# A change to a kernel

A Trainium2 kernel in raw Bass. Each change is traced through the code before it is run; then its result is given, and at the end why.

## The inputs

From the reference program:

~~~python
D_MODEL = 1024
BATCH = 1
SEQ = 1024
DEPTH = 2
N_A = DEPTH // 2
N_B = DEPTH - N_A
HEAD_DIM = 64
N_MAIN_HEADS = 12
D_MAIN = N_MAIN_HEADS * HEAD_DIM
N_MEM_HEADS = 4
D_MEMH = N_MEM_HEADS * HEAD_DIM
D_MIX = D_MAIN + D_MEMH
MEM_LEN = 256
D_DECAY_LORA = 64
D_AAA_LORA = 64
D_GATE_LORA = 160
D_SHIFT = 3 * D_MAIN + D_DECAY_LORA + D_AAA_LORA + D_GATE_LORA
D_IN_A = D_SHIFT + D_MEMH
D_IN_B = 2 * D_MAIN + D_MEMH
D_KV = 2 * D_MAIN + N_MAIN_HEADS
D_FF = 256 * (-(-8 * D_MODEL // (3 * 256)))
BLOCK_Q = 128
RMS_EPS = 1e-6
GN_EPS = 64e-5
ATTN_SCALE = HEAD_DIM ** -0.5
NEG_INF = -1e30
kernel_name = "rwkv7_fox_yoco_memory_hybrid"
_drawn_inputs = setup_inputs
def setup_inputs(seed: int = 0) -> dict:
    key = jax.random.key(seed)
    ks = iter(jax.random.split(key, 40))
    f32 = jnp.float32
    def nrm(shape, scale):
        return jax.random.normal(next(ks), shape, f32) * scale
    def gain(shape):
        return 1.0 + nrm(shape, 0.02)
    d = D_MODEL
    return {
        "x": nrm((BATCH, SEQ, d), 1.0),
        "mem": nrm((BATCH, MEM_LEN, d), 1.0),
        "mix_norm": gain((DEPTH, d)),
        "w_out": nrm((DEPTH, D_MIX, d), 0.5 * D_MIX ** -0.5),
        "mem_norm": gain((DEPTH, d)),
        "w_mem_kv": nrm((DEPTH, d, 2 * D_MEMH), d ** -0.5),
        "mem_q_gain": gain((DEPTH, HEAD_DIM)),
        "mem_k_gain": gain((DEPTH, HEAD_DIM)),
        "ffn_norm": gain((DEPTH, d)),
        "w_gate_up": nrm((DEPTH, d, 2 * D_FF), d ** -0.5),
        "w_down": nrm((DEPTH, D_FF, d), 0.5 * D_FF ** -0.5),
        "a_w_in": nrm((N_A, d, D_IN_A), d ** -0.5),
        "a_mu": jax.random.uniform(next(ks), (N_A, D_SHIFT), f32),
        "a_w0": nrm((N_A, D_MAIN), 0.5),
        "a_w_up": nrm((N_A, D_DECAY_LORA, D_MAIN), 0.1),
        "a_a0": nrm((N_A, D_MAIN), 0.5),
        "a_a_up": nrm((N_A, D_AAA_LORA, D_MAIN), 0.5 * D_AAA_LORA ** -0.5),
        "a_g_up": nrm((N_A, D_GATE_LORA, D_MAIN), D_GATE_LORA ** -0.5),
        "a_k_k": 0.85 + nrm((N_A, D_MAIN), 0.05),
        "a_k_a": 1.0 + nrm((N_A, D_MAIN), 0.05),
        "a_r_k": nrm((N_A, N_MAIN_HEADS, HEAD_DIM), 0.1),
        "a_lnx_g": gain((N_A, D_MAIN)),
        "a_lnx_b": nrm((N_A, D_MAIN), 0.02),
        "kv_norm": gain((d,)),
        "w_kv": nrm((d, D_KV), d ** -0.5),
        "b_f": 2.0 + nrm((N_MAIN_HEADS,), 0.5),
        "k_gain": gain((HEAD_DIM,)),
        "b_w_in": nrm((N_B, d, D_IN_B), d ** -0.5),
        "b_q_gain": gain((N_B, HEAD_DIM)),
    }
def setup_inputs(seed=0):
    import zlib
    import numpy as np
    out = dict(_drawn_inputs(seed))
    spreads = {}
    factors = {'mix_norm': 5.516,
     'mem_norm': 27.988,
     'mem_q_gain': 27.265,
     'mem_k_gain': 28.731,
     'ffn_norm': 20.93,
     'a_k_k': 64.0,
     'a_k_a': 3.89,
     'a_lnx_g': 64.0,
     'a_lnx_b': 64.0,
     'kv_norm': 50.464,
     'k_gain': 155.452,
     'b_q_gain': 51.049,
     'a_w0': 2.811,
     'a_w_up': 3.545,
     'b_f': 9.479}
    for name, (base, spread) in spreads.items():
        noise = np.random.default_rng([zlib.crc32(name.encode()), seed]).standard_normal(out[name].shape)
        drawn = base * np.exp(spread * noise) if base else spread * noise
        out[name] = __import__('jax').numpy.asarray(drawn.astype(out[name].dtype))
    for name, factor in factors.items():
        out[name] = (out[name] * factor).astype(out[name].dtype)
    return out
~~~

## The kernel

This version passes the check below. Parts that the changes do not touch are left out, as marked.

~~~python
from contextlib import ExitStack
from collections import namedtuple
import math
import numpy as np
import concourse.bass as bass
from concourse import mybir
ALU = mybir.AluOpType
ACT = mybir.ActivationFunctionType
F32 = mybir.dt.float32
F32R = mybir.dt.float32r
AX_X = mybir.AxisListType.X
P = 128
D = 1024
KT = D // P
T = 1024
TT = T // P
HALF = 512
M = 256
HD = 64
D_MAIN = 768
PAIRS = D_MAIN // P
MEM_PAIRS = 2
D_FF = 2816
FT = D_FF // P
# ... lines 25 to 28 left out
C = 64
# ... lines 30 to 39 left out
LEVELS = 5
# ... lines 41 to 43 left out
def shape_constants():
# ... lines 45 to 67 left out
    place, at = {}, 0
    for k, v in out.items():
        place[k] = (at, at + v.shape[1])
        at += v.shape[1]
    return np.concatenate(list(out.values()), 1), place
class Program:
# ... lines 74 to 93 left out
        self.vector_link = self.sem("vector_link")
# ... lines 95 to 104 left out
    def linker(self, engine, semaphore):
        done = [0]
        def link(instruction):
            done[0] += 1
            instruction.then_inc(semaphore, 1)
            engine.wait_ge(semaphore, done[0])
        return link
    def sb(self, ctx, name, shape, dt=F32, side="left"):
        return ctx.enter_context(self.nc.sbuf_tensor(name, shape, dt, side=side))
    def strip(self, w, row0, tiles, col0, cols=P):
        return (w[row0:row0 + tiles * P, col0:col0 + cols].rearrange("(k p) c -> p k c", p=P), tiles, cols)
    def list_units(self):
        i = self.ins
        self.strips, self.units, self.block_at = [], [], []
# ... lines 119 to 149 left out
        for l in range(2):
# ... lines 151 to 161 left out
            for f in range(FT):
                gate, up = (self.strip(i["w_gate_up"][l], 0, KT, o + f * P) for o in (0, D_FF))
# ... lines 164 to 175 left out
        for u, _ in self.block_at:
# ... lines 177 to 186 left out
        src, tiles, cols, _ = self.strips[s]
# ... lines 188 to 201 left out
        _, tiles, cols, _ = self.strips[s]
# ... lines 203 to 240 left out
    def early_sums(self, dve, u, parts=(0, 1)):
        unit, before = self.units[u], self.units[u - 1]
        a11, _, s2, s1, _, _, a22 = (self.block_source(unit.first + i) for i in range(7))
# ... lines 244 to 253 left out
        _, _, s2, _, s3, s4, a22 = (self.block_source(unit.first + i) for i in range(7))
# ... lines 255 to 268 left out
    def plain_gemm(self, pe, u, banks, operand, kind="fm", width=T, before_k=None):
# ... lines 270 to 272 left out
        mm = None
        tiles = sum(unit.sizes)
        n = min(width, HALF)
        parts = width // n
# ... lines 277 to 302 left out
    def halves(self, hi, lo, width=T):
# ... lines 304 to 323 left out
            self.ps = ctx.enter_context(nc.psum_tensor("ps", [P, 8, HALF], F32))
# ... lines 325 to 375 left out
    def const(self, name):
        a, b = self.place[name]
        return self.k[:, a:b]
    def mask_ht(self, name):
        return self.const(name).rearrange("p (a b c) -> p a b c", a=1, b=1).broadcast_to([P, 2, 2, C])
    def phase_load(self):
        nc, ins, ps = self.nc, self.ins, self.ps
        with ExitStack() as scope:
# ... lines 384 to 451 left out
            def _(dve):
                link = self.linker(dve, self.vector_link)
# ... lines 454 to 482 left out
                nc.tensor.transpose(ps[:, 4, 0:rows], stage[0:rows, :], self.const("ident")[0:rows, 0:rows]).then_inc(params_turned, 1)
# ... lines 484 to 505 left out
        nc, ps = self.nc, self.ps
# ... lines 507 to 528 left out
        return before if i in (0, 2) else None
# ... lines 530 to 551 left out
    def norm_and_gemm(self, block, name, plan, work, gain):
        nc, ps = self.nc, self.ps
        sq, rms, scaled, evac = (work[n] for n in ("sq", "rms", "scaled", "evac"))
# ... lines 555 to 564 left out
        stored = [sem(f"stored{r}") for r in range(3)]
# ... lines 566 to 577 left out
        before = lambda i, kind: kinds[:i].count(kind)
# ... lines 579 to 773 left out
        def _(act):
            link = self.linker(act, soft)
            self.norm_act(act, gain, sq)
            for i, (kind, c) in enumerate(plan[:taken]):
# ... lines 778 to 812 left out
                if i in heads:
                    act.wait_ge(head_sums, j + 1)
                    nc.scalar.activation(sq[:, j % 2, 0:w], self.bank2(3)[:, 0:w], ACT.Sqrt, scale=1.0 / HD,
                                         bias=self.const("rms_eps")).then_inc(head_root, 1)
# ... lines 817 to 824 left out
        def _(dve):
            link = self.linker(dve, self.vector_link)
# ... lines 827 to 829 left out
            for i, (kind, c) in enumerate(plan[:taken]):
# ... lines 831 to 847 left out
                if i >= 3 and kind not in ("shift", "vt"):
                    dve.wait_ge(stored[i % 3], 16 * (i // 3))
                if kind == "shift":
                    mu = self.param("mu", c) if c < 20 else self.param("mu_last")
                    j = before(i, "shift")
                    nc.vector.tensor_tensor(scaled[:, j % 2, :], u, rms[:], ALU.mult).then_inc(self.psum_free, 1)
                    dve.wait_ge(self.psum_free, i + 1)
                    dve.wait_ge(shifted, j + 1)
                    nc.vector.scalar_tensor_tensor(
                        out=out[:, 1:T], in0=scaled[:, j % 2, 0:T - 1], scalar=mu, in1=out[:, 1:T], op0=ALU.mult, op1=ALU.add).then_inc(formed, 1)
# ... lines 858 to 864 left out
                elif kind == "vt":
# ... lines 866 to 868 left out
                    nc.vector.tensor_tensor(scaled[:, j % 2, :], u, rms[:], ALU.mult).then_inc(self.psum_free, 1)
# ... lines 870 to 927 left out
                        mm = nc.tensor.transpose(ps[:, 6 + t // 4, (t % 4) * P:(t % 4 + 1) * P], scaled[:, j % 2, t * P:(t + 1) * P], self.const("ident"))
# ... lines 929 to 944 left out
    def bank2(self, slot):
        return self.ps[:, 2 * slot:2 * slot + 2, :].rearrange("p b c -> p (b c)")
    def phase_project(self):
        nc, ps, X, st, bh, bl, tokens = self.nc, self.ps, self.X, self.st, self.bh, self.bl, self.tokens
        u0, end = self.first["proj"], self.first["out1"]
        N = len(PROJ_PAIRS)
# ... lines 951 to 974 left out
        with ExitStack() as ctx:
            self.phase_begins("proj")
            sg = self.sem
# ... lines 978 to 981 left out
            snapped, summed, scaled = sg("snapped"), sg("summed"), sg("scaled")
            head_sq, head_sums, head_root, head_rn, head_out = (sg("head_" + n) for n in ("sq", "sums", "root", "rn", "out"))
            v_turned, v_out, gate_out = sg("v_turned"), sg("v_out"), sg("gate_out")
            stored = [[sg(f"stored{r}_{i}") for i in range(2)] for r in range(2)]
# ... lines 986 to 988 left out
            def _(sp):
                def store(p, i):
# ... lines 991 to 998 left out
                    sp.dma_start(two(dst), out(p, i)).then_inc(stored[p % 2][i] if p < N else self.gates_kept, 16)
                def first_operands():
# ... lines 1001 to 1003 left out
                    for r in range(2):
                        for i in range(2):
                            sp.wait_ge(stored[r][i], 16 * len(range(r or 2, max(wanted) + 1, 2)))
# ... lines 1007 to 1027 left out
                for r in range(2):
                    for i in range(2):
                        sp.wait_ge(stored[r][i], 16 * len(range(r or 2, N, 2)))
# ... lines 1031 to 1038 left out
            def _(act):
# ... lines 1040 to 1047 left out
                def square_head(j):
                    p, i = heads[j]
                    act.wait_ge(scaled, scale_no(p, i))
# ... lines 1051 to 1053 left out
                def root_head(j):
                    act.wait_ge(head_sums, j + 1)
                    nc.scalar.activation(head_work(j), ps[:, 6:8, :], ACT.Sqrt, scale=1.0 / HD, bias=self.const("rms_eps")).then_inc(head_root, 1)
                def open_gate(p, i):
                    act.wait_ge(scaled, scale_no(p, i))
# ... lines 1059 to 1080 left out
                nc.scalar.activation(tokens[:, 0, :], tokens[:, 1, :], ACT.Sqrt, scale=1.0 / D, bias=self.const("rms_eps")).then_inc(self.root, 1)
# ... lines 1082 to 1092 left out
                for p in range(1, N + 1):
# ... lines 1094 to 1102 left out
                    if p > 1:
                        act.wait_ge(self.block_done, j + 1)
                        if p > 2:
                            act.wait_ge(stored[p % 2][0], 16 * ((p - 1) // 2))
# ... lines 1107 to 1119 left out
                    if p > 1:
                        act.wait_ge(self.block_done, j + 4)
                        if p > 2:
                            act.wait_ge(stored[p % 2][1], 16 * ((p - 1) // 2))
# ... lines 1124 to 1157 left out
            def _(dve):
# ... lines 1159 to 1166 left out
                def scale(p, i):
# ... lines 1168 to 1173 left out
                    tt(out(p, i), out(p, i), rms, ALU.mult).then_inc(scaled, 1)
# ... lines 1175 to 1205 left out
                nc.vector.tensor_copy(tokens[:, 0, :], ps[:, 6, 0:TT]).then_inc(sums_joined, 1)
                dve.wait_ge(sums_joined, 1)
                tt(tokens[:, 1, :], tokens[:, 0, :], ps[:, 6, TT:2 * TT], ALU.add).then_inc(sums_joined, 1)
# ... lines 1209 to 1252 left out
            def _(pe):
# ... lines 1254 to 1270 left out
                def column_sums(at, semaphore):
                    for t in range(TT):
                        tokens_at = slice(t * P, (t + 1) * P)
                        parts = (acc[:, tokens_at], square[:, tokens_at], kept_flat[t // 4][:, (t % 4) * P:(t % 4 + 1) * P])
# ... lines 1275 to 1297 left out
                def turn_values(p):
                    pe.wait_ge(scaled, scale_no(p, 1))
# ... lines 1300 to 1342 left out
    def phase_rwkv(self):
        nc, ins, ps = self.nc, self.ins, self.ps
        STEPS = T // 256
        S = PAIRS * STEPS
        NC = T // C
        with ExitStack() as ctx:
# ... lines 1349 to 1380 left out
            mem_in, gates_in = sem("mem_in"), sem("gates_in")
# ... lines 1382 to 1401 left out
            last = len(self.a_plan) - 1
# ... lines 1403 to 1405 left out
            ident = self.const("ident")
# ... lines 1407 to 1414 left out
            place = lambda s, l: (s + 1) % STEPS * LEVELS + l - 1
# ... lines 1416 to 1433 left out
            def _(sp):
# ... lines 1435 to 1455 left out
                sp.wait_ge(mem_in, 3 * 16 * MEM_PAIRS)
            @block.tensor
            def _(pe):
                mmul = nc.tensor.matmul
                def side_product(bank, parts, semaphore):
# ... lines 1461 to 1528 left out
                def norm_spread(p, j):
                    pe.wait_ge(gn_rn, p + 1)
                    last = p == PAIRS - 1
# ... lines 1532 to 1537 left out
                    spread_half(j, 6 + j if last else 7, small_gn[:, 1, :]).then_inc(gn_bc, 1)
# ... lines 1539 to 1703 left out
            def _(act):
# ... lines 1705 to 1810 left out
                nc.scalar.activation(y[:, 1, :], y[:, 0, :], ACT.Copy, scale=self.param("one_minus_mu", strip)).then_inc(strip_kept, 1)
# ... lines 1812 to 1830 left out
            def _(pool):
                def roots(buffer, done):
                    nc.gpsimd.tensor_tensor(buffer[:, 1, :], buffer[:, 0, :], self.const("minus_half"), ALU.pow).then_inc(done, 1)
                link = self.linker(pool, pool_link)
# ... lines 1835 to 1894 left out
            def _(dve):
                link = self.linker(dve, self.vector_link)
                tt, stt, ts = nc.vector.tensor_tensor, nc.vector.scalar_tensor_tensor, nc.vector.tensor_scalar
                def prepare(p, stage, j=0):
# ... lines 1899 to 1909 left out
                    elif stage == "k":
                        dve.wait_ge(rate_done, p + 1)
                        dve.wait_ge(kk_used, 2 * p + 2)
                        link(tt(kp, kp, tmp[:], ALU.mult))
# ... lines 1914 to 1916 left out
                    elif stage == "b_decay":
                        dve.wait_ge(cum_ready, p + 1)
                        dve.wait_ge(rate_done, p + 1)
                        link(tt(ap, ap, cum[:], ALU.mult))
# ... lines 1921 to 1937 left out
                def group_norm(p, stage, j=0):
# ... lines 1939 to 1945 left out
                    elif stage == "bonus":
                        dve.wait_ge(gn_formed, 2 * p + 2)
                        link(tt(yp, yp, bonus[:, p % 3, :], ALU.add))
# ... lines 1949 to 1951 left out
                def side_work(s, l):
                    w, r = window(s), place(s, l)
# ... lines 1954 to 2001 left out
                def tail(o, i):
                    p, q = o // STEPS, o % STEPS
                    four = lambda x: x.rearrange("p (t b) c -> p b t c", t=2)
                    if i == "gh":
# ... lines 2006 to 2008 left out
                        decay = kept(p)[:, 4 * q:4 * q + 4].rearrange("p (t b c) -> p b t c", t=2, c=1).broadcast_to([P, 2, 2, C])
                        tt(four(hmat[:]), pair_banks(4, 4 * C, 0), decay, ALU.mult).then_inc(gh_ready, 1)
# ... lines 2011 to 2037 left out
                dve.wait_ge(self.block_done, self.done(self.first["in_a"] + last))
                tt(y[:, 0, :], self.bank2(strip_bank), self.mix_rms[:], ALU.mult).then_inc(strip_scaled, 1)
                piece(0, 4)
                nc.vector.memset(dec[:, :, 0:1], 1.0)
                link(nc.vector.memset(runs[:], 1.0))
                link(nc.vector.memset(chunks(runs[:])[:, :, 0:1], 0.0))
                dve.wait_ge(strip_kept, 1)
                stt(out=y[:, 1, 1:T], in0=y[:, 0, 0:T - 1], scalar=self.param("mu", strip), in1=y[:, 1, 1:T],
# ... lines 2046 to 2069 left out
                            piece(s + 1, 3)
                        side_work(s, l)
                        if s + 1 < S and l in (1, 5):
                            piece(s + 1, {1: 2, 5: 4}[l])
                        if o >= 0 and l >= 3:
                            tail(o, {3: 0, 4: 2, 5: "y"}[l])
                group_norm(PAIRS - 1, "ms")
                for j in range(2):
                    group_norm(PAIRS - 1, "scale", j)
                group_norm(PAIRS - 1, "bonus")
                group_norm(PAIRS - 1, "out")
        self.phase_over()
    def spread(self, cols, slot, tiles=TT):
        nc, ps = self.nc, self.ps
        for t in range(tiles):
            for h in range(2):
                mm = nc.tensor.matmul(ps[h * HD:(h + 1) * HD, 2 * slot + t // 4, (t % 4) * P:(t % 4 + 1) * P],
                                      cols[:, 2 * t + h:2 * t + h + 1].broadcast_to([P, HD]), self.const("ident"), start=True, stop=True)
        return mm
    def fox_operands(self, b):
        flat = lambda x: x.rearrange("p a c -> p (a c)").bitcast(F32)
        bh = self.bh
        return (flat(bh[:, 3 * b, 0:2, :]), flat(bh[:, 3 * b, 2:4, :]), flat(bh[:, 3 * b + 1, 0:2, :]), flat(bh[:, 3 * b + 1, 2:4, :]),
                bh[:, 3 * b + 2, :, :].rearrange("p (h a) c -> p h (a c)", h=2).bitcast(F32))
    def phase_fox(self):
        nc, ps = self.nc, self.ps
        with ExitStack() as ctx:
            sb = lambda n, shape: self.sb(ctx, f"fox_{n}", shape)
            self.phase_begins("fox")
# ... lines 2099 to 2111 stand in the diff
            units = [(p, t) for p in range(PAIRS) for t in (7, 3, 6, 2, 5, 1, 4, 0)]
            N = len(units)
# ... lines 2114 to 2119 stand in the diff
            def _(sp):
                for p in range(1, PAIRS):
                    b = p % 2
                    if p >= 2:
                        sp.wait_ge(stored, 2 * (p - 1))
                    if p == 2:
                        sp.wait_ge(self.gates_kept, 2 * 16)
                    sp.dma_start(q[b], self.u_dram[p]).then_inc(qk_in, 16)
                    sp.dma_start(k[b], self.kv_dram[p]).then_inc(qk_in, 16)
                    sp.dma_start(decay[b], self.c_dram[2 * p:2 * p + 2, :].partition_broadcast(P)).then_inc(rest_in, 16)
                    sp.dma_start(v[b].rearrange("p a c -> p (a c)"), self.kv_dram[6 + p]).then_inc(rest_in, 16)
                    sp.dma_start(gate[b], self.u_dram[6 + p]).then_inc(rest_in, 16)
                    if p == 1:
                        for s in self.late_loads:
                            self.load_strip(sp, s)
                    sp.wait_ge(qk_in, 32 * p)
                    sp.wait_ge(rest_in, 48 * p)
                self.fetch_mem(sp, 1, 12, mem_in)
# ... lines 2138 to 2152 stand in the diff
                def scores(n):
                    p, t = units[n]
# ... lines 2155 to 2167 stand in the diff
                    if n % TT == 0:
                        rest_wait(pe, p)
                    pe.wait_ge(copied_d, turns(n + 1))
                    pe.wait_ge(copied_a, turns(n + 1))
                    if n % 4 == 0:
# ... lines 2173 to 2192 stand in the diff
                            pe.wait_ge(copied_d, turns(n))
                        else:
                            pe.wait_ge(copied_a, turns(n))
                        for j in range(t + 1):
                            mm = nc.tensor.transpose(ps[:, 4 + h, j * P:(j + 1) * P], prob[:, n % 2, h, j * P:(j + 1) * P], self.const("ident"))
                        mm.then_inc((turned_d, turned_a)[h], 1)
                def spread_shares(g):
                    pe.wait_ge(shared, g + 1)
                    for u in range(8):
                        mm = mmul(ps[hs[u % 2], 7, u // 2 * P:(u // 2 + 1) * P], share[:, g % 2, u:u + 1].broadcast_to([P, HD]),
                                  self.const("ident"), start=True, stop=True)
                    mm.then_inc(spread, 1)
                for i in range(N + 2):
                    if i < N:
                        scores(i)
                    if 1 <= i <= N:
# ... lines 2209 to 2218 stand in the diff
                def turned_copy(n, h):
                    t = units[n][1]
# ... lines 2221 to 2228 stand in the diff
                for i in range(N + 1):
                    for h in range(2):
                        if i >= 1:
# ... lines 2232 to 2298 stand in the diff
        name = f"mem{layer}"
        with ExitStack() as ctx:
            sb = lambda n, shape: self.sb(ctx, f"{name}_{n}", shape)
            self.phase_begins(name)
            sg = self.sem
            MT = M // P
            q, k, v = self.X[:, PAIRS:KT, :], self.mem_k, self.mem_v
            prob, prob_t = sb("prob", [P, 3, 2, M]), sb("prob_t", [P, 2, 2 * MT, P])
            least = sb("least", [P, 2, 2])
            total, share = sb("total", [P, 2, 8]), sb("share", [P, 2, 8])
            scale = sb("scale", [P, 2, HALF])
            scored, lowest, exped = sg("scored"), sg("lowest"), sg("exped")
            turned, copied = sg("turned"), sg("copied")
            shared, spread, scaled, summed, stored = sg("shared"), sg("spread"), sg("scaled"), sg("summed"), sg("stored")
            block = ctx.enter_context(nc.Block())
            refill = range(self.block_upto, self.first_block(self.first["out0"]) + 6) if layer == 0 else range(0)
            loads = self.loads_after(refill.stop) if layer == 0 else []
            units = [(p, t) for p in range(MEM_PAIRS) for t in range(TT)]
            N = len(units)
            hs = (slice(0, HD), slice(HD, P))
            scores = lambda n: ps[:, n % 2 * 2:n % 2 * 2 + 2, 0:M]
            turns = lambda n: ps[:, 4 + n % 2, :]
            outs, shares = ps[:, 6, :], ps[:, 7, :]
            @block.sync
            def _(sp):
                for s in loads:
                    self.load_strip(sp, s)
            @block.gpsimd
            def _(pool):
# ... lines 2328 to 2330 left out
            def _(pe):
                mmul = nc.tensor.matmul
                def score(n):
                    p, t = units[n]
                    if n >= 2:
                        pe.wait_ge(exped, n - 1)
                    for h in range(2):
                        mm = mmul(scores(n)[:, h, :], q[hs[h], p, t * P:(t + 1) * P], k[hs[h], p, :], start=True, stop=True)
                    mm.then_inc(scored, 1)
                def turn(n):
                    pe.wait_ge(exped, n + 1)
                    if n >= 2:
                        pe.wait_ge(copied, n - 1)
                    for h in range(2):
                        for j in range(MT):
                            at = MT * h + j
                            mm = nc.tensor.transpose(turns(n)[:, at * P:(at + 1) * P], prob[:, n % 3, h, j * P:(j + 1) * P], self.const("ident"))
                    mm.then_inc(turned, 1)
                def values(n):
# ... lines 2350 to 2352 left out
                    if n % 4 == 0 and g >= 1:
                        pe.wait_ge(stored, g)
                    for j in range(MT):
                        for h in range(2):
                            mm = mmul(outs[hs[h], n % 4 * P:(n % 4 + 1) * P], v[:, p, j, hs[h]], prob_t[:, n % 2, MT * h + j, :],
# ... lines 2358 to 2360 left out
                def spread_shares(g):
                    pe.wait_ge(shared, g + 1)
                    if g >= 1:
                        pe.wait_ge(scaled, g)
                    for u in range(8):
                        mm = mmul(shares[hs[u % 2], u // 2 * P:(u // 2 + 1) * P], share[:, g % 2, u:u + 1].broadcast_to([P, HD]),
                                  self.const("ident"), start=True, stop=True)
                    mm.then_inc(spread, 1)
                for i in range(N + 2):
                    if i < N:
                        score(i)
                    if 1 <= i <= N:
                        turn(i - 1)
                        if i % 4 == 0:
                            spread_shares(i // 4 - 1)
# ... lines 2376 to 2378 left out
            def _(act):
                for i in range(N + 2):
                    n = i
                    if n < N:
                        act.wait_ge(lowest, n + 1)
# ... lines 2384 to 2387 left out
                        for h in range(2):
                            u = 2 * (n % 4) + h
                            last = nc.scalar.activation(prob[:, n % 3, h, :], scores(n)[:, h, :], ACT.Exp, bias=least[:, n % 2, h:h + 1], scale=-1.0,
                                                        accum_out=total[:, n // 4 % 2, u:u + 1])
                        last.then_inc(exped, 1)
                    if i % 4 == 0 and i >= 4:
                        g = i // 4 - 1
                        act.wait_ge(spread, g + 1)
                        if g >= 2:
                            act.wait_ge(stored, g - 1)
                        nc.scalar.activation(scale[:, g % 2, :], shares, ACT.Copy).then_inc(scaled, 1)
                    if i % 2 == 0 and 2 <= i < 2 + 2 * PAIRS:
                        c = i // 2 - 1
                        nc.scalar.activation(self.hh[:, c, :], self.X[:, c, :], ACT.Copy).then_inc(self.h_hi, 1)
            @block.vector
            def _(dve):
                for i in range(N + 2):
                    n = i
                    if n < N:
                        dve.wait_ge(scored, n + 1)
                        if n >= 2:
                            dve.wait_ge(exped, n - 1)
                        nc.vector.tensor_reduce(least[:, n % 2, :], scores(n), AX_X, ALU.min).then_inc(lowest, 1)
                    n = i - 1
                    if 0 <= n < N and n % 4 == 3:
                        g = n // 4
                        dve.wait_ge(exped, n + 1)
                        if g >= 2:
                            dve.wait_ge(spread, g - 1)
                        nc.vector.reciprocal(share[:, g % 2, :], total[:, g % 2, :]).then_inc(shared, 1)
                    if 0 <= n < N:
                        dve.wait_ge(turned, n + 1)
                        nc.vector.tensor_copy(prob_t[:, n % 2].rearrange("p a c -> p (a c)"), turns(n)).then_inc(copied, 1)
# ... lines 2421 to 2424 left out
                    if i % 4 == 1 and i >= 5:
# ... lines 2426 to 2428 left out
                        dve.wait_ge(scaled, g + 1)
                        nc.vector.tensor_tensor(self.X[:, PAIRS + p, (t - 3) * P:(t + 1) * P], outs, scale[:, g % 2, :], ALU.mult).then_inc(stored, 1)
# ... lines 2431 to 2433 left out
    def phase_out_and_ffn(self, l, scope, kept_scope):
        nc, ps = self.nc, self.ps
        self.st = self.sb(scope, f"stage{l}", [P, HK, HALF])
        acc = self.st[:, 0:2, :].rearrange("p a c -> p (a c)")
        s0 = self.first[f"out{l}"]
        with ExitStack() as ctx:
            self.alloc_h(ctx, f"o{l}")
            sq = self.sb(ctx, f"sq_o{l}", [P, 2, T])
# ... lines 2442 to 2464 left out
            def _(act):
                for k in range(PAIRS, KT):
                    nc.scalar.activation(self.hh[:, k, :], self.X[:, k, :], ACT.Copy).then_inc(self.h_hi, 1)
                for k in range(KT - 1):
# ... lines 2469 to 2473 left out
                    nc.scalar.activation(self.X[:, k, :], self.X[:, k, :], ACT.Copy, scale=self.param(f"ffn_norm{l}", k))
            @block.vector
            def _(dve):
# ... lines 2477 to 2480 left out
                for i in range(KT):
                    dve.wait_ge(self.block_done, self.done(s0 + i))
                    nc.vector.tensor_tensor(self.X[:, i, :], self.X[:, i, :], self.bank2(i % 3), ALU.add).then_inc(self.psum_free, 1)
# ... lines 2484 to 2498 left out
    def phase_ffn(self, l, acc, scope, kept_scope):
        nc, ps, X, st = self.nc, self.ps, self.X, self.st
# ... lines 2501 to 2506 left out
        with ExitStack() as ctx:
            self.bh = self.sb(kept_scope, f"b_hi{l}", [P, 7, HK, HALF], F32R, "right" if l == 0 else "left")
# ... lines 2509 to 2512 left out
            sg = self.sem
            rms_spread, t_formed, t_hi, t_lo = sg("rms_spread"), sg("t_formed"), sg("t_hi"), sg("t_lo")
            snapped, summed, scaled, silu_done = sg("snapped"), sg("summed"), sg("scaled"), sg("silu")
# ... lines 2516 to 2524 left out
            gate = lambda f: X[:, 4 + 2 * (f % 2):6 + 2 * (f % 2), H2]
# ... lines 2526 to 2653 left out
            def _(act):
# ... lines 2655 to 2660 left out
                def silu(f):
                    act.wait_ge(scaled, f + 1)
                    nc.scalar.activation(gate(f), gate(f), ACT.Silu).then_inc(silu_done, 1)
# ... lines 2664 to 2672 left out
                for k in range(KT):
                    if k == 2:
                        nc.scalar.activation(staged(1), X[:, KT - 1, :], ACT.Square).then_inc(self.squared, 1)
                    if k == KT - 1:
                        act.wait_ge(self.strip_kept, 16 * (l + 1))
                        act.wait_ge(self.squared, 1)
                        nc.scalar.activation(X[:, k, :], X[:, k, :], ACT.Copy, scale=self.param(f"ffn_norm{l}", k)).then_inc(self.squared, 1)
# ... lines 2680 to 2682 left out
                nc.scalar.activation(tokens[:, 0, :], ps[:, 6, 0:TT], ACT.Sqrt, scale=1.0 / D, bias=self.const("rms_eps")).then_inc(self.root, 1)
# ... lines 2684 to 2688 left out
                copy(gate(0), ps[:, 0:2, :]).then_inc(snapped, 1)
# ... lines 2690 to 2699 left out
                for f in range(1, FT):
# ... lines 2701 to 2710 left out
                    copy(gate(f)[:, 0, :], ps[:, b, :]).then_inc(snapped, 1)
# ... lines 2712 to 2715 left out
                    copy(gate(f)[:, 1, :], ps[:, b, :]).then_inc(snapped, 1)
# ... lines 2717 to 2772 left out
            def _(dve):
# ... lines 2774 to 2778 left out
                def scale_gate(f):
# ... lines 2780 to 2784 left out
                    tt(gate(f), gate(f), rms, ALU.mult).then_inc(scaled, 1)
                def scale_up(f):
# ... lines 2787 to 2790 left out
                    tt(up(f), up(f), gate(f), ALU.mult).then_inc(act_full, 1)
# ... lines 2792 to 2870 left out
                for f in range(1, FT):
                    j, b = first(f), base(f + 1)
                    last = f == FT - 1
# ... lines 2874 to 2878 left out
                    tt(gate(f)[:, 0, :], gate(f)[:, 0, :], ps[:, b + 2, :], ALU.add).then_inc(summed, 1)
# ... lines 2880 to 2890 left out
                    tt(gate(f)[:, 1, :], gate(f)[:, 1, :], ps[:, b + 1, :], ALU.add).then_inc(summed, 1)
# ... lines 2892 to 3047 left out
    def phase_store(self):
        nc, ps = self.nc, self.ps
        with ExitStack() as ctx:
# ... lines 3051 to 3065 left out
            def _(dve):
                link = self.linker(dve, self.vector_link)
                for t in range(0, TT, 2):
                    dve.wait_ge(turned, t + 1)
                    nc.vector.tensor_copy(xo[:, t, :], self.bank2(t % 4)).then_inc(even_out, 1)
            @block.scalar
            def _(act):
                for t in range(1, TT, 2):
                    act.wait_ge(turned, t + 1)
                    nc.scalar.activation(xo[:, t, :], self.bank2(t % 4), ACT.Copy).then_inc(odd_out, 1)
            @block.sync
            def _(sp):
# ... lines 3078 to 3080 left out
                sp.wait_ge(out_stored, 16 * TT)
# ... lines 3082 to 3084 left out
def kernel(**inputs):
# ... lines 3086 to 3088 left out
    consts, place = shape_constants()
# ... lines 3090 to 3096 left out
    program.place = place
# ... lines 3098 to 3100 left out
~~~

## The check

Each version is built for the chip and then run in the instruction-level simulator with its race detector on. The run must end, and the outputs must be finite and agree with the reference within bounds. A version can fail by a data race, a semaphore race, a deadlock, NaN or inf, wrong values, a read of memory that it has not written, or a refusal by the build. The simulator fills memory that was never written with NaN and refuses most reads of bytes that still belong to an earlier tile.

## Change 1, to the kernel above

~~~diff
--- before.py
+++ after.py
@@ -2099,13 +2099,14 @@
             sg = self.sem
             q, k, v, gate, decay = zip(*(self.fox_operands(b) for b in range(2)))
             v = [x.rearrange("p (a c) -> p a c", a=TT) for x in v]
-            decay_masked = sb("decay_masked", [P, 2, 2, T])
+            future = sb("future", [P, HALF])
+            decay_masked = sb("decay_masked", [P, 3, 2, HALF])
             prob, prob_t = sb("prob", [P, 2, 2, T]), sb("prob_t", [P, 2, 2, TT, P])
             least = sb("least", [P, 2, 2, 2])
             total, share = sb("total", [P, 2, 8]), sb("share", [P, 2, 8])
             scale = sb("scale", [P, 2, HALF])
-            qk_in, rest_in, masked, mem_in = sg("qk_in"), sg("rest_in"), sg("masked"), sg("mem_in")
-            scored, lowest, exped = sg("scored"), sg("lowest"), sg("exped")
+            qk_in, rest_in, masked, mem_in, future_link = sg("qk_in"), sg("rest_in"), sg("masked"), sg("mem_in"), sg("future_link")
+            scored, reduced, exped = sg("scored"), sg("reduced"), sg("exped")
             turned_d, turned_a, copied_d, copied_a = sg("turned_d"), sg("turned_a"), sg("copied_d"), sg("copied_a")
             shared, spread, scaled, summed, stored = sg("shared"), sg("spread"), sg("scaled"), sg("summed"), sg("stored")
             block = ctx.enter_context(nc.Block())
@@ -2114,6 +2115,16 @@
             hs = (slice(0, HD), slice(HD, P))
             wide = lambda n: units[n][1] >= 4
             turns = lambda n: sum(2 if wide(m) else 1 for m in range(n))
+            by_dve = lambda n: {7: 4, 6: 3, 5: 2, 4: 2}[units[n][1]]
+            parts = [(n, a) for n in range(N) for a in range(2 if wide(n) else 1)]
+            part_at = {x: i for i, x in enumerate(parts)}
+            last_part = lambda n: 1 if wide(n) else 0
+            part_keys = lambda n, a: (a * HALF, min((units[n][1] + 1) * P, (a + 1) * HALF))
+            part_bank = lambda n, a, h: ps[:, 2 * h + part_at[n, a] % 2, 0:part_keys(n, a)[1] - part_keys(n, a)[0]]
+            reductions = {x: i + 1 for i, x in enumerate((n, h, a) for n in range(N) for h in range(2) for a in range(2 if wide(n) else 1))}
+            place = lambda n: 3 - n % 4
+            four_tiles = lambda x, n: x.rearrange("p (b s c) -> p s b c", b=2, c=P)[:, 2 * (1 - n // 4 % 2):2 * (1 - n // 4 % 2) + 2]
+            as_tiles = lambda x: x.rearrange("p (s b c) -> p s b c", b=2, c=P)
             def rest_wait(engine, p):
                 engine.wait_ge(rest_in if p else self.fox_rest, 48 * max(p, 1))
             @block.sync
@@ -2138,15 +2149,18 @@
                 sp.wait_ge(mem_in, 3 * 16 * MEM_PAIRS)
             @block.gpsimd
             def _(pool):
-                future = self.const("future")
-                for p in range(PAIRS):
-                    rest_wait(pool, p)
-                    if p >= 2:
-                        pool.wait_ge(lowest, 2 * TT * (p - 1))
-                    for _, t in units[TT * p:TT * (p + 1)]:
-                        at = slice(t * P, (t + 1) * P)
-                        for h in range(2):
-                            nc.gpsimd.tensor_tensor(decay_masked[:, p % 2, h, at], decay[p % 2][:, h, at], future, ALU.add).then_inc(masked, 1)
+                link = self.linker(pool, future_link)
+                nc.gpsimd.memset(future[:, 0:HALF - P], 0.0)
+                link(nc.gpsimd.tensor_copy(future[:, HALF - P:HALF], self.const("future")))
+                for n, (p, t) in enumerate(units):
+                    if n % TT == 0:
+                        rest_wait(pool, p)
+                    lo, hi = part_keys(n, last_part(n))
+                    for h in range(2):
+                        if n >= 3:
+                            pool.wait_ge(reduced, reductions[n - 3, h, last_part(n - 3)])
+                        nc.gpsimd.tensor_tensor(decay_masked[:, n % 3, h, 0:hi - lo], decay[p % 2][:, h, lo:hi],
+                                                future[:, HALF - (hi - lo):HALF], ALU.add).then_inc(masked, 1)
             @block.tensor
             def _(pe):
                 mmul = nc.tensor.matmul
@@ -2155,13 +2169,14 @@
                     b = p % 2
                     if n % TT == 0:
                         pe.wait_ge(qk_in if p else self.fox_first, 32 * max(p, 1))
-                    nk = (t + 1) * P
-                    pe.wait_ge(lowest, 2 * n)
-                    for c in range(0, nk, HALF):
-                        w = min(HALF, nk - c)
+                    for a in range(last_part(n) + 1):
+                        lo, hi = part_keys(n, a)
+                        if part_at[n, a] >= 2:
+                            m, c = parts[part_at[n, a] - 2]
+                            pe.wait_ge(reduced, reductions[m, 1, c])
                         for h in range(2):
-                            mm = mmul(ps[:, 2 * h + c // HALF, 0:w], q[b][hs[h], t * P:(t + 1) * P], k[b][hs[h], c:c + w], start=True, stop=True)
-                    mm.then_inc(scored, 1)
+                            mm = mmul(part_bank(n, a, h), q[b][hs[h], t * P:(t + 1) * P], k[b][hs[h], lo:hi], start=True, stop=True)
+                        mm.then_inc(scored, 1)
                 def values(n):
                     p, t = units[n]
                     b = p % 2
@@ -2173,20 +2188,21 @@
                         pe.wait_ge(stored, n // 4)
                     for j in range(t + 1):
                         for h in range(2):
-                            mm = mmul(ps[hs[h], 6, n % 4 * P:(n % 4 + 1) * P], v[b][:, j, hs[h]], prob_t[:, n % 2, h, j, :], start=(j == 0), stop=(j == t))
+                            mm = mmul(ps[hs[h], 6, place(n) * P:(place(n) + 1) * P], v[b][:, j, hs[h]], prob_t[:, n % 2, h, j, :], start=(j == 0), stop=(j == t))
                     if n % 4 == 3:
                         mm.then_inc(summed, 1)
                 def turn(n, h):
                     p, t = units[n]
                     pe.wait_ge(exped, 2 * n + h + 1)
                     if wide(n):
+                        d = by_dve(n)
                         pe.wait_ge(copied_d, turns(n) + h)
-                        for j in range(4):
+                        for j in range(d):
                             mm = nc.tensor.transpose(ps[:, 4, j * P:(j + 1) * P], prob[:, n % 2, h, j * P:(j + 1) * P], self.const("ident"))
                         mm.then_inc(turned_d, 1)
                         pe.wait_ge(copied_a, turns(n) + h)
-                        for j in range(4, t + 1):
-                            mm = nc.tensor.transpose(ps[:, 5, (j - 4) * P:(j - 3) * P], prob[:, n % 2, h, j * P:(j + 1) * P], self.const("ident"))
+                        for j in range(d, t + 1):
+                            mm = nc.tensor.transpose(ps[:, 5, (j - d) * P:(j - d + 1) * P], prob[:, n % 2, h, j * P:(j + 1) * P], self.const("ident"))
                         mm.then_inc(turned_a, 1)
                     else:
                         if h == 0:
@@ -2209,10 +2225,10 @@
                         turn(i - 1, 0)
                     if i >= 2:
                         values(i - 2)
+                        if i % 4 == 1:
+                            spread_shares(i // 4 - 1)
                     if 1 <= i <= N:
                         turn(i - 1, 1)
-                        if i % 4 == 0:
-                            spread_shares(i // 4 - 1)
             @block.scalar
             def _(act):
                 flat = lambda x: x.rearrange("p a c -> p (a c)")
@@ -2221,8 +2237,9 @@
                     if h == 0 and n >= 2:
                         act.wait_ge(copied_a, turns(n - 1))
                     if wide(n):
+                        d = by_dve(n)
                         act.wait_ge(turned_a, turns(n) + h + 1)
-                        nc.scalar.activation(flat(prob_t[:, n % 2, h, 4:t + 1, :]), ps[:, 5, 0:(t - 3) * P], ACT.Copy).then_inc(copied_a, 1)
+                        nc.scalar.activation(flat(prob_t[:, n % 2, h, d:t + 1, :]), ps[:, 5, 0:(t + 1 - d) * P], ACT.Copy).then_inc(copied_a, 1)
                     elif h == 1:
                         act.wait_ge(turned_a, turns(n) + 1)
                         nc.scalar.activation(flat(prob_t[:, n % 2, h, 0:t + 1, :]), ps[:, 5, 0:(t + 1) * P], ACT.Copy).then_inc(copied_a, 1)
@@ -2232,67 +2249,68 @@
                             turned_copy(i - 1, h)
                         if i < N:
                             n, nk = i, (units[i][1] + 1) * P
-                            act.wait_ge(lowest, 2 * n + h + 1)
+                            act.wait_ge(reduced, reductions[n, h, last_part(n)])
                             if n >= 8 and n % 4 == 0 and h == 0:
                                 act.wait_ge(shared, n // 4 - 1)
-                            u = 2 * (n % 4) + h
+                            u = 2 * place(n) + h
                             nc.scalar.activation(prob[:, n % 2, h, 0:nk], prob[:, n % 2, h, 0:nk], ACT.Exp, bias=least[:, n % 2, h, 1:2], scale=-1.0,
                                                  accum_out=total[:, n // 4 % 2, u:u + 1]).then_inc(exped, 1)
             @block.vector
             def _(dve):
-                link = self.linker(dve, self.vector_link)
                 flat = lambda x: x.rearrange("p a c -> p (a c)")
-                for i in range(N + 3):
-                    n = i - 2
-                    if 0 <= n < N and n % 4 == 3:
-                        p, t = units[n]
-                        dve.wait_ge(spread, n // 4 + 1)
-                        for m in range(4):
-                            last = nc.vector.tensor_tensor(scale[:, n // 4 % 2, m * P:(m + 1) * P], ps[:, 7, m * P:(m + 1) * P],
-                                                           gate[p % 2][:, units[n - 3 + m][1] * P:(units[n - 3 + m][1] + 1) * P], ALU.mult)
-                        last.then_inc(scaled, 1)
-                    n = i
-                    if n < N:
-                        p, t = units[n]
-                        nk = (t + 1) * P
-                        dve.wait_ge(masked, 2 * (n + 1))
-                        dve.wait_ge(scored, n + 1)
-                        if n >= 2:
+                def reduce(n, h):
+                    p, t = units[n]
+                    for a in range(last_part(n) + 1):
+                        lo, hi = part_keys(n, a)
+                        last = a == last_part(n)
+                        dve.wait_ge(scored, part_at[n, a] + 1)
+                        if a == 0 and h == 0 and n >= 2:
                             dve.wait_ge(turned_d, turns(n - 1))
                             dve.wait_ge(turned_a, turns(n - 1))
-                    for h in range(2):
-                        if n < N:
-                            s = self.bank2(h)
-                            if t:
-                                link(nc.vector.tensor_tensor_reduce(
-                                    out=prob[:, n % 2, h, 0:nk - P], in0=s[:, 0:nk - P], in1=decay[p % 2][:, h, 0:nk - P], scale=1.0, scalar=3e38,
-                                    op0=ALU.add, op1=ALU.min, accum_out=least[:, n % 2, h, 0:1]))
-                            nc.vector.tensor_tensor_reduce(
-                                out=prob[:, n % 2, h, nk - P:nk], in0=s[:, nk - P:nk], in1=decay_masked[:, p % 2, h, nk - P:nk], scale=1.0,
-                                scalar=least[:, n % 2, h, 0:1] if t else 3e38, op0=ALU.add, op1=ALU.min,
-                                accum_out=least[:, n % 2, h, 1:2]).then_inc(lowest, 1)
-                        m = n - 1
-                        if 0 <= m < N:
-                            tm = units[m][1]
-                            if wide(m):
-                                dve.wait_ge(turned_d, turns(m) + h + 1)
-                                nc.vector.tensor_copy(flat(prob_t[:, m % 2, h, 0:4, :]), ps[:, 4, :]).then_inc(copied_d, 1)
-                            elif h == 0:
-                                dve.wait_ge(turned_d, turns(m) + 1)
-                                nc.vector.tensor_copy(flat(prob_t[:, m % 2, h, 0:tm + 1, :]), ps[:, 4, 0:(tm + 1) * P]).then_inc(copied_d, 1)
-                    n = i - 1
-                    if 0 <= n < N and n % 4 == 3:
+                        if last:
+                            dve.wait_ge(masked, 2 * n + h + 1)
+                        if a:
+                            dve.wait_ge(reduced, reductions[n, h, 0])
+                        nc.vector.tensor_tensor_reduce(
+                            out=prob[:, n % 2, h, lo:hi], in0=part_bank(n, a, h),
+                            in1=decay_masked[:, n % 3, h, 0:hi - lo] if last else decay[p % 2][:, h, lo:hi], scale=1.0,
+                            scalar=least[:, n % 2, h, 0:1] if a else 3e38, op0=ALU.add, op1=ALU.min,
+                            accum_out=least[:, n % 2, h, 1:2] if last else least[:, n % 2, h, 0:1]).then_inc(reduced, 1)
+                def turned_copy(m, h):
+                    tm = units[m][1]
+                    if wide(m):
+                        d = by_dve(m)
+                        dve.wait_ge(turned_d, turns(m) + h + 1)
+                        nc.vector.tensor_copy(flat(prob_t[:, m % 2, h, 0:d, :]), ps[:, 4, 0:d * P]).then_inc(copied_d, 1)
+                    elif h == 0:
+                        dve.wait_ge(turned_d, turns(m) + 1)
+                        nc.vector.tensor_copy(flat(prob_t[:, m % 2, h, 0:tm + 1, :]), ps[:, 4, 0:(tm + 1) * P]).then_inc(copied_d, 1)
+                def ends_four(n):
+                    return 0 <= n < N and n % 4 == 3
+                for i in range(N + 2):
+                    if i < N:
+                        reduce(i, 0)
+                    if ends_four(i - 1):
+                        n = i - 1
                         dve.wait_ge(exped, 2 * n + 2)
                         nc.vector.reciprocal(share[:, n // 4 % 2, :], total[:, n // 4 % 2, :]).then_inc(shared, 1)
-                    n = i - 2
-                    if 0 <= n < N and n % 4 == 3:
-                        p, t = units[n]
+                    if 1 <= i <= N:
+                        turned_copy(i - 1, 0)
+                    if i < N:
+                        reduce(i, 1)
+                    if ends_four(i - 2):
+                        n = i - 2
+                        p = units[n][0]
+                        dve.wait_ge(spread, n // 4 + 1)
+                        nc.vector.tensor_tensor(as_tiles(scale[:, n // 4 % 2, :]), as_tiles(ps[:, 7, :]), four_tiles(gate[p % 2], n), ALU.mult).then_inc(scaled, 1)
+                    if 1 <= i <= N:
+                        turned_copy(i - 1, 1)
+                    if ends_four(i - 2):
+                        n = i - 2
+                        p = units[n][0]
                         dve.wait_ge(summed, n // 4 + 1)
                         dve.wait_ge(scaled, n // 4 + 1)
-                        for m in range(4):
-                            last = nc.vector.tensor_tensor(self.X[:, p, units[n - 3 + m][1] * P:(units[n - 3 + m][1] + 1) * P], ps[:, 6, m * P:(m + 1) * P],
-                                                           scale[:, n // 4 % 2, m * P:(m + 1) * P], ALU.mult)
-                        last.then_inc(stored, 1)
+                        nc.vector.tensor_tensor(four_tiles(self.X[:, p, :], n), as_tiles(ps[:, 6, :]), as_tiles(scale[:, n // 4 % 2, :]), ALU.mult).then_inc(stored, 1)
         self.phase_over()
     def phase_mem_attention(self, layer):
         nc, ps = self.nc, self.ps
~~~

### Trace

1. Hunks in order.
- Allocation: `future` [P,512] is new (2 KiB), and `decay_masked` goes from [P,2,2,T] (16 KiB) to [P,3,2,512] (12 KiB). `future_link` is new and `lowest` becomes `reduced`.
- Helpers: `parts`, `part_bank`, `reductions`, `place`, `four_tiles`, `as_tiles`, `by_dve`.
- Pool: builds `future`, then writes one masked last part per unit and head into slot n%3.
- PE `scores`: works per part, bank 2h + index%2, with one `scored` per part.
- PE `values`, `turn`: column `place(n)` in bank 6; tiles split at d between banks 4 and 5.
- PE loop: `spread_shares` moves to i%4==1, after `values`.
- ACT: copies from d, waits on `reduced`, uses column `2*place(n)+h` of `total`.
- DVE: `reduce`, `turned_copy`, the reciprocal, scale and output products are reordered, and the up-front wait `dve.wait_ge(masked, 2 * (n + 1))` becomes a wait inside `reduce`.

2. Space and legality. Growth is +2 KiB -4 KiB, so the phase shrinks. The product `as_tiles(ps[:, 7, :])` times `four_tiles(gate[p % 2], n)` has one PSUM input and P plus three free dims; partitions stay in dim 0. Pool touches only SBUF. Nothing illegal appears.

3. Tile order. Is the output placed right? For n=0..3, t=7,3,6,2 and `place` = 3,2,1,0, so columns 0..3 hold t=2,6,3,7. `four_tiles` with n//4%2=0 takes s=2:4; t=4b+s gives, in (s,b) order, 2,6,3,7. For n=4..7, t=5,1,4,0, columns hold 0,4,1,5, and s=0:2 gives 0,4,1,5. Shares use u=2*place+h, and `spread_shares` writes column u//2 on head u%2. The orders agree.

4. Score banks. Parts: n=0 has 0,1; n=1 has 2; n=2 has 3,4; n=3 has 5. Part 2 reuses banks 0 and 2 and waits `reductions[0,1,0]` = 3, the DVE's third `reduced` (order: h0a0, h0a1, h1a0, h1a1). Part 3 waits `reductions[0,1,1]` = 4, and part 4 waits `reductions[1,1,0]` = 6. Each value covers both heads of the old part, since h=0 comes earlier on the DVE. A part of the other parity lies in other banks, so PE writing and DVE reading do not collide.

5. Could those waits lock? `scores(2)` at PE i=2 needs `reduce(1,1)`, which follows `turned_copy(0,0)` on the DVE, which needs `turn(0,0)` at PE i=1. That has been issued. At i=5 the DVE waits `spread` 1 before `turned_copy(4,1)`; PE i=5 runs `values(3)` and `spread_shares(0)` before `turn(4,1)`, and `shared` 1 comes from the DVE at i=4. `values(4)` at PE i=6 needs `stored` 1 from DVE i=5. At the end, i=49 is N+1 and 49%4==1, so group 11 is spread, and the DVE loop also reaches 49. No cycle.

6. Split copies. t=7: 4+4; t=6: 3+4; t=5: 2+4; t=4: 2+3; bank 5 holds at most four tiles. Tile 3 of `prob_t[:, 0]` was DVE's for n=0 and is ACT's for n=2. `values(0)` waits both `copied_d` and `copied_a` and precedes `turn(2,0)` on PE; the Trainium skill's TensorE page says matmuls complete in program order, so ACT's wait on `turned_a` orders the overwrite.

7. `least` and `total`. The a=1 reduction reads `least[..., 0:1]` after `dve.wait_ge(reduced, reductions[n, h, 0])`. Overwriting `least[n%2]` follows `turned_d` at `turns(n - 1)`, which implies `turn(n-2,1)` and so both exps of n-2. `total` is reused after `shared` n//4-1. For bank 7, `shared` g+1 follows the DVE's own wait on `scaled` g, so the old read is finished.

8. Pool. `future` columns 384..511 hold the mask and the rest zero; for t=3 the slice is 0:512, for t=0 it is 384:512, so the diagonal block meets the mask. The memset has no increment of its own, while the wait is on the following copy; GPSIMD is FIFO per core by the Trainium skill, so the copy's increment covers the memset too. Slot n%3 is reused after `reductions[n - 3, h, last_part(n - 3)]`. These bytes are ordered.

9. The removed wait: what else did it carry? Pool calls `rest_wait(pool, p)` before its first masked write of a pair, so the old wait on `masked` ahead of both reductions also told the DVE that `decay[b]` had landed. Now `reduce` has `if last: dve.wait_ge(masked, 2 * n + h + 1)`. For a wide unit, a=0 is not last, and its operand is `decay[p % 2][:, h, lo:hi]`, read directly from the DMA's buffer.

10. Run n=8 (p=1, t=7, h=0, a=0). The DVE waits `scored` at part_at+1 = 13, then `turned_d` and `turned_a` at turns(7) = 11. `scores(8)` waits `qk_in` 32 and bank reuse, not `rest_in`. The turned counts come from `turn(6, ...)`, whose inputs belong to p=0. PE's own rest wait is in `values(8)`, at i=10, later. ACT has none. Pool's wait for p=1 shows only through `masked` 17, which the DVE awaits at a=1, after the a=0 read.

11. Does sync close it? For p=1 it issues q, k, then `sp.dma_start(decay[b], ...).then_inc(rest_in, 16)`. `qk_in` at 32 covers q and k only. The Trainium skill's DMA page says completion is not FIFO per issuing engine and that only the full semaphore count means all data has landed. The later `sp.wait_ge(rest_in, 48 * p)` signals nothing to the DVE. So the write of `decay[1]` and the DVE read of columns 0:512 are unordered.

12. Other pairs. For p=2, n=16 repeats this: the refill of `decay[0]` waits `stored` 2, but the read waits only `qk_in` 64 through PE. For p=0, n=0, PE waits `fox_first`; within this phase `fox_rest` reaches the DVE only with `masked` 1. Where the first pair's loads are issued, and whether anything before the phase waits for them, is left out; pairs 1 to 5 do not depend on that. Head 1 is safe, since (8,0,1) has awaited `masked` 17 by then.

13. Weighing. Tile order, banks, counts and progress all close. The a=0, h=0 reduction of the first unit of each of pairs 1 to 5 reads decay with no path from its DMA's completion. That lack of order exists on every schedule, while stale values or NaN would need the DMA to be late. A data race on `decay` is the likeliest first report.

Verdict before the run: it fails with a data race (chance of passing: 8 in 100).

### Result

The version failed with a data race.

~~~text
RaceCondition: Single-core race (core 0)
READ(b_hi0) without proper synchronization with prior op WRITE(b_hi0) that updates fox_rest_in to 16, but this READ only waited on fox_rest_in >= 0 since its last clear or decrement (12 increments before that are not counted). The prior op is SDMA packets on HWDGE queue of SP (qSPDynamicHW) engines 0,1,2,3,4,5,6,7,8,9,10,11,12,13,14,15 (#377 on engine 0).
Prior Instruction I-23971 :  SP DMACopy out=[dt.float32@b_hi0_set+10240:[[14336, 128], [1, 2048]]] in=[dt.float32@c_dram_set+2048:[[0, 128], [1, 2048]]] queue=qSPDynamicHW mode=Copy oob_is_err=True cce_op=AluOpType.bypass single_packet=False ant_dge_precooked=True  update:S[fox_rest_in]+=16
Current Instruction I-26279 : DVE TENSOR_TENSOR_REDUCE_ADD_MIN wait:S[fox_turned_a]>=11 out=[dt.float32@fox_prob_set:[[4096, 128], [1, 512]], dt.float32@fox_least_set:[[8, 128], [1, 1]]] in=[dt.float32@ps_set:[[4096, 128], [1, 512]], dt.float32@b_hi0_set+10240:[[14336, 128], [1, 512]], 300000000000000000000000000000000000000, 1] isa_opcode=174 verify=True op_name=TENSOR_TENSOR_REDUCE_ADD_MIN rd1_en=True subdim=0 shape=CustomDveShape.TTSS imm2=0.0 row=1 perf_max=0 stateful=False 
~~~

## Trying a fix

Step 11 found it: I-23971 is sync's pair-1 load of `decay[1]`, raising `fox_rest_in`; I-26279 is DVE's unit-8, head-0, a=0 reduction, whose `fox_turned_a` wait of 11 implies no landing. One DVE `rest_wait` per pair also covers step 12's refills.

~~~diff
--- before.py
+++ after.py
@@ -2261,4 +2261,6 @@
                 def reduce(n, h):
                     p, t = units[n]
+                    if n % TT == 0 and h == 0:
+                        rest_wait(dve, p)
                     for a in range(last_part(n) + 1):
                         lo, hi = part_keys(n, a)
~~~

DVE now awaits 48p counts, every rest load of the pair, before its first direct read; pair 0 awaits `fox_rest`. Progress holds: pair p's refill needs `stored` 2(p-1), which DVE gives at i=8p-7, before it waits at i=8p. No space or increment changes. The run reached unit 8, so the first units drew no earlier report; later refills and the final group remain the risk. Chance of passing: 88 in 100.

The patched version passed the check.

The run confirms that the patch removes the race and that no other check failed in the simulator; the patched version was not run on a chip. It cures the fault. As the three loads share one semaphore, the DVE's first reduction of a pair also waits for v and gate; the earlier `masked` wait carried the same order. The printed lines show no other place to mend.

## Why change 1 failed

Before the change, the up-front `masked` wait put the DVE's reads of `decay[b]` after the load that fills it, through Pool's own rest wait; change 1 keeps that wait only ahead of a unit's last part. On a chip the unprotected read could return stale or partly landed values; this was not run on a chip.

The trace in hindsight. The forecast before the first run was right, and for the right cause; steps 9 to 11 decide it and hold. Step 7 gives one false reason: for a narrow unit n-2, `turned_d` at `turns(n - 1)` implies only `turn(n-2,0)`, since head 1 raises `turned_a`. The DVE waits on both counts before it overwrites `least[n%2]`, so the conclusion stands.

The result settles that pair 1 is caught first. Step 12 left the first pair open, because its early loads are left out; the message does not touch it, and the patched version waits on `fox_rest` there too. The repeats at pairs 2 to 5 follow from the code but are not separately reported. The passing run of the patched version supports, in the simulator, the conclusions of steps 2 to 8.

To carry over. When a wait is removed, moved later or made conditional, check which other operands it also ordered, such as those that a DMA loads. A read of those that now comes before the wait needs some other path from the write that fills them, for a DMA for instance one from its full semaphore count; one wait ahead of the first such read on an engine serves the later ones too, until the bytes are filled again.
